# A change to a kernel

A Trainium2 kernel in Tile. Each change is traced through the code before it is run; then its result is given, and at the end why.

## The inputs

From the reference program:

~~~python
D_MODEL = 2048
BATCH = 1
SEQ = 256
DEPTH = 1
N_BRANCH = 4
BRANCH_WIDTH = 512
EPS = 1e-6
N_MOD = 6
DA_HEADS = 4
DA_QK_DIM = 64
DA_V_DIM = 128
Q_BLOCK = 128
N_BUCKETS = 32
MAX_DISTANCE = 128
ML_HEADS = 4
ML_DIM = 128
ML_CONV = 4
GLA_HEADS = 4
GLA_DK = 64
GLA_DV = 128
GLA_RANK = 16
GLA_TAU = 16.0
CHUNK = 64
S5_CH = 16
S5_GROUPS = BRANCH_WIDTH // S5_CH
S5_STATE = 64
FFN_HIDDEN = -(-(8 * D_MODEL) // (3 * 256)) * 256
DA_QK_W = DA_HEADS * 2 * DA_QK_DIM
DA_V_W = DA_HEADS * DA_V_DIM
ML_W = ML_HEADS * ML_DIM
GLA_K_W = GLA_HEADS * GLA_DK
GLA_V_W = GLA_HEADS * GLA_DV
IN_SPLITS = (DA_QK_W, DA_QK_W, DA_V_W,
             ML_W, ML_W, ML_W, ML_W, ML_HEADS, ML_HEADS,
             GLA_K_W, GLA_K_W, GLA_V_W, GLA_V_W, GLA_RANK,
             BRANCH_WIDTH)
IN_WIDTH = sum(IN_SPLITS)
kernel_name = 'hybrid_gated_parallel_mixer_trunk'
~~~

The reference program's inputs, by name, type and shape:

~~~text
x: float32 [1, 256, 2048]
c: float32 [1, 2048]
ada_w: float32 [1, 2048, 12288]
ada_b: float32 [1, 12288]
norm_g: float32 [1, 4, 2048]
w_in: float32 [1, 2048, 5656]
rel_bias: float32 [32, 4]
diff_lambda: float32 [1, 4, 64]
ml_conv: float32 [1, 4, 1024]
ml_gate_b: float32 [1, 2, 4]
gla_wa2: float32 [1, 16, 256]
gla_ba: float32 [1, 256]
s5_a_re: float32 [1, 32, 64]
s5_a_im: float32 [1, 32, 64]
s5_log_dt: float32 [1, 32]
s5_b_re: float32 [1, 32, 64, 16]
s5_b_im: float32 [1, 32, 64, 16]
s5_c_re: float32 [1, 32, 16, 64]
s5_c_im: float32 [1, 32, 16, 64]
s5_d: float32 [1, 32, 16]
s5_glu_w: float32 [1, 512, 512]
s5_glu_b: float32 [1, 512]
w_branch: float32 [1, 4, 512, 2048]
w_gate: float32 [1, 4, 2048, 2048]
b_gate: float32 [1, 4, 2048]
w_out: float32 [1, 2048, 2048]
ffn_w_in: float32 [1, 2048, 11264]
ffn_w_out: float32 [1, 5632, 2048]
~~~

## The kernel

This version passes the check below.

~~~python
import math
from contextlib import ExitStack
import numpy as np
import concourse.bass as bass
import concourse.tile as tile
from concourse import mybir
from concourse._compat import with_exitstack
F32 = mybir.dt.float32
F32R = mybir.dt.float32r
I32 = mybir.dt.int32
AF = mybir.ActivationFunctionType
ALU = mybir.AluOpType
AX = mybir.AxisListType
PSUM = bass.MemoryType.PSUM
DRAM = bass.MemoryType.DRAM
P = 128
SEQ = 256
D = 2048
NK = D // P
HID = 5632
NJ = HID // P
EPS = 1e-6
LAM_INIT = 0.8 - 0.6 * math.exp(-0.3 * 0)
ROUNDS = (4, 4, 4, 4)
CH = 1024
NB = 4
NR = 3
NF4 = 15
NA = 4
HP = 300
SER = 3
AW = (0,1)*6
NPRE = 1
AR = (0.5, 0.5, 0.5, 0.5)
AB = 1
NATIVE = ()
S5R = (0.67, 0.67, 0.67, 0.67)
NLEAD = 4
GROUPS = ("gl_r", "gl_v", "da_q", "da_k", "da_v", "s5_u", "ml_q", "ml_k", "ml_v", "ml_o", "gl_qk")
TOKEN_MAJOR = ("da_v", "ml_v", "ml_o", "gl_v", "gl_r")
NEG = -1.0e30
MAGIC = 12582912.0
TWO_PI = 2.0 * math.pi
PI_LO = 3.1415925
VP = {}
_o = 0
for _n, _w in (("ada_b", 96), ("norm_g", 64), ("b_gate", 64), ("glu_b", 4), ("s5_d", 4), ("gla_ba", 2),
               ("conv", 32), ("a_re", 16), ("a_im", 16), ("log_dt", 16), ("ml_gb", 2)):
    VP[_n] = (_o, _o + _w)
    _o += _w
VPW = _o
@with_exitstack
def trunk(ctx: ExitStack, tc: tile.TileContext, A: dict, out: bass.AP, dbg=None):
    nc = tc.nc
    ve, se, te, sy = nc.vector, nc.scalar, nc.tensor, nc.sync
    def tt(o, a, b, op):
        return ve.tensor_tensor(out=o, in0=a, in1=b, op=op)
    def ts(o, a, s1, s2, op0, op1=None):
        if op1 is None:
            return ve.tensor_scalar(out=o, in0=a, scalar1=s1, scalar2=None, op0=op0)
        return ve.tensor_scalar(out=o, in0=a, scalar1=s1, scalar2=s2, op0=op0, op1=op1)
    def stt(o, a, s, b, op0, op1, accum=None):
        return ve.scalar_tensor_tensor(out=o, in0=a, scalar=s, in1=b, op0=op0, op1=op1, accum_out=accum)
    def act(o, i, f, bias=None, scale=None, accum=None):
        kw = {}
        if bias is not None:
            kw["bias"] = bias
        if scale is not None:
            kw["scale"] = scale
        if accum is not None:
            kw["accum_out"] = accum
        return se.activation(out=o, in_=i, func=f, **kw)
    def mm(o, l, r, start, stop):
        return te.matmul(o, lhsT=l, rhs=r, start=start, stop=stop, skip_group_check=True)
    def tap(name, ap):
        if dbg is not None and name in dbg:
            sy.dma_start(dbg[name], ap)
    MUL, ADD, SUB, MAX, MIN = ALU.mult, ALU.add, ALU.subtract, ALU.max, ALU.min
    cp = ctx.enter_context(tc.tile_pool(name="cp", bufs=1))
    ring = ctx.enter_context(tc.tile_pool(name="ring", bufs=1))
    hxp = ctx.enter_context(tc.tile_pool(name="hxp", bufs=NK))
    pmm = ctx.enter_context(tc.tile_pool(name="pmm", bufs=4, space=PSUM))
    pmx = ctx.enter_context(tc.tile_pool(name="pmx", bufs=2, space=PSUM))
    ps5 = ctx.enter_context(tc.tile_pool(name="ps5", bufs=1, space=PSUM))
    def mmtile():
        return pmm.tile([P, 512], F32, name="mmt", tag="mmt")
    def mxtile():
        return pmx.tile([P, 512], F32, name="mxt", tag="mxt")
    early = [None]
    def load(src, ada=False):
        if ada and early[0] is not None:
            raw = early[0].tile([P, 2048], F32, name="raw0", tag="raw0", bufs=NA)
        else:
            raw = ring.tile([P, 2048], F32, name="raw", tag="raw", bufs=NR)
        w = src.shape[-1]
        sy.dma_start(raw[:, :w], src)
        return raw[:, :w]
    def split(raw, pool=None, nb=NB):
        pool = pool or ring
        parts = []
        for h in range(0, raw.shape[-1], CH):
            s = raw[:, h : min(h + CH, raw.shape[-1])]
            n = s.shape[-1]
            hi = pool.tile([P, CH], F32R, name="whi", tag="whi", bufs=nb)
            lo = pool.tile([P, CH], F32R, name="wlo", tag="wlo", bufs=nb)
            se.copy(hi[:, :n], s)
            tt(lo[:, :n], s, hi[:, :n].bitcast(F32), SUB)
            parts.append((hi, lo))
        def get(off, width):
            hi, lo = parts[off // CH]
            o = off % CH
            return hi[:, o : o + width], lo[:, o : o + width]
        return get
    def weights(src, pool=None, nb=NB):
        return split(load(src), pool, nb)
    cb = cp.tile([P, D], F32, name="cb")
    vp = cp.tile([P, VPW], F32, name="vp")
    ones = cp.tile([P, P], F32, name="ones")
    ve.memset(ones, 1.0)
    epst = cp.tile([P, 1], F32, name="epst")
    ve.memset(epst, EPS)
    def V(name):
        a, b = VP[name]
        return vp[:, a:b]
    mixers = ExitStack()
    f4 = mixers.enter_context(tc.tile_pool(name="f4", bufs=NF4))
    first = ExitStack()
    fp = first.enter_context(tc.tile_pool(name="fp", bufs=1))
    early[0] = fp
    def f4t(name):
        return f4.tile([P, 4, 256], F32, name=name, tag="f4")
    for q in range(2):
        t = f4t("crow").rearrange("p a b -> p (a b)")
        sy.dma_start(t[0:1, :], A["c_row"][:, q * 1024 : q * 1024 + 1024])
        for b in range(2):
            ps = mmtile()
            mm(ps, ones[0:1, :], t[0:1, b * 512 : b * 512 + 512], True, True)
            c = q * 1024 + b * 512
            act(cb[:, c : c + 512], ps, AF.Silu)
    ada = cp.tile([P, 96], F32, name="ada")
    def ada_tile(v, j):
        raw = load(A["ada"][v, j], ada=True)
        col = ada[:, v * 16 + j : v * 16 + j + 1]
        stt(raw, raw, 1.0, cb, MUL, MUL, accum=col)
        if v > 1 and j == 15:
            tt(ada[:, v * 16 : v * 16 + 16], ada[:, v * 16 : v * 16 + 16], vp[:, v * 16 : v * 16 + 16], ADD)
    todo = [(v, j) for v in (2, 3, 4) for j in range(NK)]
    def take_ada(n):
        for _ in range(n):
            if todo:
                ada_tile(*todo.pop(0))
    for j in range(NPRE):
        ada_tile(0, j)
        ada_tile(1, j)
    sy.dma_start(vp, A["vp"])
    xq = []
    for q in range(4):
        t = f4t(f"xT{q}")
        sy.dma_start(t, A["xT"][:, 4 * q : 4 * q + 4, :])
        xq.append(t)
    pss = mxtile()
    for q in range(4):
        sq = f4t("sq")
        act(sq, xq[q], AF.Square)
        for k in range(4):
            mm(pss[:, :256], ones, sq[:, k, :], q == 0 and k == 0, q == 3 and k == 3)
    rb = fp.tile([P, 256], F32, name="rb")
    act(rb, pss[:, :256], AF.Sqrt, bias=epst, scale=1.0 / D)
    ve.reciprocal(out=rb, in_=rb)
    amul = cp.tile([P, 32], F32, name="amul")
    hx = []
    def chunks():
        for j in range(NK):
            for v in range(2):
                if j >= NPRE:
                    ada_tile(v, j)
                    yield
            x = xq[j // 4][:, j % 4, :]
            tt(ada[:, j : 32 : 16], ada[:, j : 32 : 16], vp[:, j : 32 : 16], ADD)
            t = hxp.tile([P, 512], F32R, name="hx", tag="hx")
            a = amul[:, j : j + 1]
            stt(a, ada[:, 16 + j : 17 + j], 1.0, vp[:, 96 + j : 97 + j], ADD, MUL)
            stt(x, x, a, rb, MUL, MUL)
            act(x, x, AF.Identity, bias=ada[:, j : j + 1])
            se.copy(t[:, 0:256], x)
            tt(t[:, 256:512], x, t[:, 0:256].bitcast(F32), SUB)
            hx.append(t)
            yield
    chunk_steps = chunks()
    def mm3(o, whl, xhl, start, stop):
        wh, wl = whl
        mm(o, wh, xhl[:, 0:256], start, False)
        mm(o, wh, xhl[:, 256:512], False, False)
        mm(o, wl, xhl[:, 0:256], False, stop)
    def mm3t(o, whl, xhl, tok, start, stop):
        wh, wl = whl
        xh = xhl[:, tok * P : tok * P + P]
        xl = xhl[:, 256 + tok * P : 256 + tok * P + P]
        mm(o, xh, wh, start, False)
        mm(o, xh, wl, False, False)
        mm(o, xl, wh, False, stop)
    proj = {}
    held = {"gl_r": [mxtile(), mxtile()],
            "gl_v": [ps5.tile([P, 512], F32, name="hs0", tag="ys"), ps5.tile([P, 512], F32, name="hs1", tag="bu")]}
    small = cp.tile([P, 256], F32, name="small")
    def group_mm(gname, banks, get, ks, f, l):
        for b in range(2):
            if gname in TOKEN_MAJOR:
                for i, (o, k) in enumerate(ks):
                    mm3t(banks[b], get(o * 512, 512), hx[k], b, f and i == 0, l and i == len(ks) - 1)
            else:
                for n in range(2):
                    for i, (o, k) in enumerate(ks):
                        mm3(banks[b][:, n * 256 : n * 256 + 256], get(o * 512 + (2 * b + n) * P, P),
                            hx[k], f and n == 0 and i == 0, l and i == len(ks) - 1)
    def group_out(gname, banks, first):
        if first:
            proj[gname] = f4t(gname)
        flat = proj[gname].rearrange("p a b -> p (a b)")
        for b in range(2):
            dst = flat[:, b * 512 : b * 512 + 512]
            if first:
                se.copy(dst, banks[b])
            else:
                tt(dst, banks[b], dst, ADD)
    def need(j):
        while len(hx) <= j:
            next(chunk_steps)
    k0 = 0
    for r, kr in enumerate(ROUNDS):
        last = r == len(ROUNDS) - 1
        ahead = 0 if last else 3 * ROUNDS[r + 1]
        rest = GROUPS
        if r == 0:
            lead, rest = GROUPS[:NLEAD], GROUPS[NLEAD:]
            lb = {g: held[g] if g in held else [mmtile(), mmtile()] for g in lead}
            for ka in range(0, kr, 2):
                kb = min(ka + 2, kr)
                need(kb - 1)
                for g, gname in enumerate(lead):
                    get = weights(A["w_in0"][g][:, ka * 512 : kb * 512])
                    group_mm(gname, lb[gname], get, [(k - ka, k) for k in range(ka, kb)], ka == 0, kb == kr)
            for gname in lead:
                if gname not in held:
                    group_out(gname, lb[gname], True)
        need(k0 + kr - 1)
        for i, gname in enumerate(rest):
            g = GROUPS.index(gname)
            gets = [weights(A[f"w_in{r}"][g][:, c : min(c + 2048, kr * 512)]) for c in range(0, kr * 512, 2048)]
            def get(off, width):
                return gets[off // 2048](off % 2048, width)
            keep = gname in held
            banks = held[gname] if keep else [mmtile(), mmtile()]
            group_mm(gname, banks, get, [(k, k0 + k) for k in range(kr)], r == 0 or not keep, True)
            if not keep or last:
                group_out(gname, banks, r == 0 or keep)
            if last:
                take_ada(AW[i])
            for _ in range(ahead * (i + 1) // len(rest) - ahead * i // len(rest)):
                next(chunk_steps)
        get = weights(A[f"w_sm{r}"])
        bank = mmtile()
        for k in range(kr):
            mm3(bank[:, :256], get(k * P, P), hx[k0 + k], k == 0, k == kr - 1)
        if r == 0:
            se.copy(small, bank[:, :256])
        else:
            tt(small, bank[:, :256], small, ADD)
        k0 += kr
    for n in GROUPS:
        tap(n, proj[n])
    tap("small", small)
    tap("ada", ada)
    first.close()
    early[0] = None
    mt = mixers.enter_context(tc.tile_pool(name="mt", bufs=2, reuse_waits="tile"))
    def A1(shape, name):
        return mt.tile(shape, F32, name=name, tag="A1", bufs=6)
    def A2(shape, name):
        return mt.tile(shape, F32, name=name, tag="A2", bufs=5)
    ident = cp.tile([P, P], F32, name="ident")
    sy.dma_start(ident, A["ident"])
    tri = mt.tile([P, P], F32, name="tri", tag="tri", bufs=1)
    sy.dma_start(tri, A["tri"])
    biasT = f4t("biasT")
    nlam = mt.tile([P, 1], F32, name="nlam", tag="nlam", bufs=1)
    dpool = mixers.enter_context(tc.tile_pool(name="dpool", bufs=1, space=DRAM))
    otag = {}
    def otile(i, h):
        t = mt.tile([P, 256], F32, name=f"o{i}{h}", tag="o", bufs=8)
        otag[i, h] = t
        return t
    def put_o(i, src):
        for h in range(4):
            ps = mxtile()
            for tb in range(2):
                te.transpose(ps[:, tb * P : tb * P + P], src[:, tb, h * P : h * P + P], ident)
            se.copy(otile(i, h), ps[:, 0:256])
            yield
    def rms_scale(ss, n, c):
        act(ss, ss, AF.Sqrt, bias=epst[: ss.shape[0]], scale=1.0 / n)
        ve.reciprocal(out=ss, in_=ss)
        if c != 1.0:
            ts(ss, ss, c, None, MUL)
    def mixer_da():
        oh = A2([33, 384], "oh")
        sy.dma_start(oh, A["onehot"])
        rl = mt.tile([33, 4], F32, name="rl", tag="rl", bufs=1)
        sy.dma_start(rl, A["relb"])
        flip = A1([P, P], "flip")
        sy.dma_start(flip, A["flip"])
        dl = A1([P, 256], "dl")
        sy.dma_start(dl, A["dlam"].broadcast_to([P, 256]))
        ps = mxtile()
        mm(ps[:4, :384], rl, oh, True, True)
        srow = A2([4, 384], "srow")
        se.copy(srow, ps[:4, :384])
        sd = dpool.tile([4, 384], F32, name="sd")
        sy.dma_start(sd, srow)
        hank = f4t("hank")
        src = bass.AP(tensor=sd.tensor, offset=sd.offset, ap=[[1, P], [384, 4], [1, 256]])
        sy.dma_start(hank, src)
        yield
        for hp in range(2):
            ps = mxtile()
            for n in range(2):
                mm(ps[:, n * 256 : n * 256 + 256], flip, hank[:, 2 * hp + n, :], n == 0, True)
            se.copy(biasT[:, 2 * hp : 2 * hp + 2, :].rearrange("p a b -> p (a b)"), ps)
        dv = dl.rearrange("p (a b d) -> p a b d", a=2, b=2)
        pr = A1([P, 2, 64], "pr")
        tt(pr, dv[:, :, 0, :], dv[:, :, 1, :], MUL)
        d2 = mt.tile([P, 2], F32, name="d2", tag="d2", bufs=1)
        ve.tensor_reduce(out=d2, in_=pr, axis=AX.X, op=ADD)
        act(d2, d2, AF.Exp)
        tt(nlam, d2[:, 1:2], d2[:, 0:1], SUB)
        ts(nlam, nlam, LAM_INIT, None, SUB)
        tap("biasT", biasT)
        yield
        q, k, v = proj["da_q"], proj["da_k"], proj["da_v"].rearrange("p a b -> p (a b)").rearrange(
            "p (t f) -> p t f", t=2)
        ob = f4t("oda").rearrange("p a b -> p (a b)").rearrange("p (t f) -> p t f", t=2)
        ss = mt.tile([P, 8], F32, name="ssa", tag="ssa", bufs=1)
        for h in range(4):
            L = [A2([P, 384], "lg") for _ in range(2)]
            st = mt.tile([P, 12], F32, name="st", tag="st")
            for m in range(2):
                ps = mxtile()
                pr = slice(m * 64, m * 64 + 64)
                mm(ps[:, 0:P], q[pr, h, 0:P], k[pr, h, 0:P], True, True)
                mm(ps[:, P:384], q[pr, h, P:256], k[pr, h, :], False, True)
                stt(L[m][:, 0:P], ps[:, 0:P], 0.125, biasT[:, h, P:256], MUL, ADD)
                stt(L[m][:, P:384], ps[:, P:384], 0.125, biasT[:, h, :], MUL, ADD)
            yield
            for tb, js in ((0, slice(0, P)), (1, slice(P, 384))):
                for m in range(2):
                    c = 2 * tb + m
                    ve.tensor_reduce(out=st[:, c : c + 1], in_=L[m][:, js], axis=AX.X, op=MAX, negate=True)
                    act(L[m][:, js], L[m][:, js], AF.Exp, bias=st[:, c : c + 1], accum=st[:, 4 + c : 5 + c])
            ve.reciprocal(out=st[:, 8:12], in_=st[:, 4:8])
            ts(st[:, 9:12:2], st[:, 9:12:2], nlam, None, MUL)
            yield
            for tb in range(2):
                J = P * (tb + 1)
                js = slice(0, P) if tb == 0 else slice(P, 384)
                c = 8 + 2 * tb
                ts(L[0][:, js], L[0][:, js], st[:, c : c + 1], None, MUL)
                stt(L[0][:, js], L[1][:, js], st[:, c + 1 : c + 2], L[0][:, js], MUL, ADD)
                pt = mxtile()
                for jb in range(tb + 1):
                    te.transpose(pt[:, jb * P : jb * P + P], L[0][:, (tb + jb) * P : (tb + jb) * P + P], ident)
                pT = A1([P, 256], "pT")
                se.copy(pT[:, :J], pt[:, :J])
                yield
                po = mxtile()
                for jb in range(tb + 1):
                    mm(po[:, :P], pT[:, jb * P : jb * P + P], v[:, jb, h * P : h * P + P], jb == 0, jb == tb)
                o = ob[:, tb, h * P : h * P + P]
                se.copy(o, po[:, :P])
                junk = A1([P, P], "jk")
                act(junk, o, AF.Square, accum=ss[:, tb * 4 + h : tb * 4 + h + 1])
            yield
        rms_scale(ss, P, 1.0 - LAM_INIT)
        o8 = ob.rearrange("p t (h e) -> p (t h) e", h=4)
        tt(o8, o8, ss.unsqueeze(2).broadcast_to([P, 8, P]), MUL)
        tap("o_a", ob)
        yield
        yield from put_o(0, ob)
    def log_sigmoid(z, e):
        act(e, z, AF.Abs)
        act(e, e, AF.Exp, scale=-1.0)
        act(e, e, AF.Ln, bias=1.0)
        stt(z, z, 0.0, e, MIN, SUB)
    def mixer_ml():
        sel = A2([4, 4, P], "sel")
        sy.dma_start(sel, A["sel"])
        qc, kc = f4t("mlqc"), f4t("mlkc")
        for src, dst, t0 in ((proj["ml_q"], qc, 0), (proj["ml_k"], kc, 4)):
            for j in range(4):
                w = V("conv")[:, (t0 + j) * 4 : (t0 + j) * 4 + 4]
                act(dst[:, j, :], src[:, j, :], AF.Copy, scale=w[:, 3:4])
                for s in (1, 2, 3):
                    stt(dst[:, j, s:], src[:, j, : 256 - s], w[:, 3 - s : 4 - s], dst[:, j, s:], MUL, ADD)
                yield
            act(dst, dst, AF.Silu)
            yield
        so = proj["ml_o"]
        act(so, so, AF.Sigmoid)
        ps = mxtile()
        mm(ps[:4, 0:256], ident[:, 0:4], small, True, True)
        mm(ps[:4, 256:512], ident[:, 4:8], small, False, True)
        gb = V("ml_gb")
        u = A1([4, 256], "mlu")
        lf = A1([4, 256], "mlf")
        act(u, ps[:4, 0:256], AF.Identity, bias=gb[:4, 0:1])
        act(lf, ps[:4, 256:512], AF.Identity, bias=gb[:4, 1:2])
        log_sigmoid(lf, A1([4, 256], "mle"))
        yield
        cm = A1([4, 256], "mcm")
        Bc = A1([4, 256], "mB")
        zr4 = A1([4, 256], "mz")
        ve.memset(zr4, 0.0)
        ve.tensor_tensor_scan(out=Bc, data0=zr4, data1=lf, initial=0.0, op0=ADD, op1=ADD)
        tt(u, u, Bc, SUB)
        ve.tensor_tensor_scan(out=cm, data0=zr4, data1=u, initial=0.0, op0=ADD, op1=MAX)
        tt(Bc, Bc, cm, ADD)
        act(Bc, Bc, AF.Exp, scale=-1.0)
        yield
        psc = mxtile()
        for b in range(2):
            mm(psc[:, b * 4 : b * 4 + 4], u[:, b * P : b * P + P], ident[:4, 0:4], b == 0, True)
        for b in range(2):
            mm(psc[:, 8 + b * 4 : 12 + b * 4], Bc[:, b * P : b * P + P], ident[:4, 0:4], False, True)
        col = mt.tile([P, 16], F32, name="mcol", tag="mcol", bufs=1)
        se.copy(col, psc[:, 0:16])
        yield
        v = proj["ml_v"].rearrange("p a b -> p (a b)").rearrange("p (t f) -> p t f", t=2)
        sov = so.rearrange("p a b -> p (a b)").rearrange("p (t f) -> p t f", t=2)
        ob = f4t("oml").rearrange("p a b -> p (a b)").rearrange("p (t f) -> p t f", t=2)
        trib = tri.unsqueeze(1).broadcast_to([P, 4, P])
        for hp in range(2):
            pb = mxtile()
            for n in range(2):
                mm(pb[:, n * 256 : n * 256 + 256], sel[:, 2 * hp + n, :], cm, n == 0, True)
            M = A2([P, 4, P], "mM")
            tt(M, pb.rearrange("p (a b) -> p a b", b=P), trib, ADD)
            E = []
            for n in range(2):
                h = 2 * hp + n
                e = A2([P, 384], "mE")
                act(e[:, 0:128], M[:, 2 * n, :], AF.Exp, bias=col[:, h : h + 1])
                act(e[:, 128:256], pb[:, n * 256 + 128 : n * 256 + 256], AF.Exp, bias=col[:, h : h + 1])
                act(e[:, 256:384], M[:, 2 * n + 1, :], AF.Exp, bias=col[:, 4 + h : 5 + h])
                E.append(e)
            yield
            for n in range(2):
                h = 2 * hp + n
                e = E[n]
                ps = mxtile()
                mm(ps[:, 0:256], kc[:, h, 0:P], qc[:, h, :], True, True)
                mm(ps[:, 256:384], kc[:, h, P:256], qc[:, h, P:256], False, True)
                stt(e, ps[:, 0:384], float(P) ** -0.5, e, MUL, MUL)
                yield
                nm = mxtile().rearrange("p (t f) -> p t f", t=2)
                hs = slice(h * P, h * P + P)
                mm(nm[:, 0, 0:P], e[:, 0:128], v[:, 0, hs], True, True)
                mm(nm[:, 0, P : P + 1], e[:, 0:128], ones[:, 0:1], False, True)
                mm(nm[:, 1, 0:P], e[:, 128:256], v[:, 0, hs], False, False)
                mm(nm[:, 1, 0:P], e[:, 256:384], v[:, 1, hs], False, True)
                mm(nm[:, 1, P : P + 1], e[:, 128:256], ones[:, 0:1], False, False)
                mm(nm[:, 1, P : P + 1], e[:, 256:384], ones[:, 0:1], False, True)
                dn = mt.tile([P, 2], F32, name="mdn", tag="mdn")
                act(dn, nm[:, :, P], AF.Abs)
                tt(dn, dn, col[:, 8 + h : 16 : 4], MAX)
                ve.reciprocal(out=dn, in_=dn)
                for tb in range(2):
                    stt(ob[:, tb, hs], nm[:, tb, 0:P], dn[:, tb : tb + 1], sov[:, tb, hs], MUL, MUL)
                yield
        tap("o_b", ob)
        yield from put_o(1, ob)
    def mixer_gl():
        act(proj["gl_r"], proj["gl_r"], AF.Silu)
        wa = A1([P, 256], "wa")
        sy.dma_start(wa, A["wa2"])
        masks = f4t("gmask").rearrange("p a b -> p (a b)").rearrange("p (l j) -> p l j", l=8)
        sy.dma_start(masks, A["gmask"])
        ps = mxtile()
        for n in range(2):
            mm(ps[:, n * 256 : n * 256 + 256], wa[:, n * P : n * P + P], small, n == 0, True)
        z = A2([P, 512], "gz")
        for n in range(2):
            act(z[:, n * 256 : n * 256 + 256], ps[:, n * 256 : n * 256 + 256], AF.Identity,
                bias=V("gla_ba")[:, n : n + 1])
        log_sigmoid(z, A2([P, 512], "gle"))
        yield
        bc = A2([P, 512], "gbc")
        zero = A1([P, 256], "gzero")
        ve.memset(zero, 0.0)
        for n in range(2):
            ve.tensor_tensor_scan(out=bc[:, n * 256 : n * 256 + 256], data0=zero,
                                  data1=z[:, n * 256 : n * 256 + 256], initial=0.0, op0=ADD, op1=ADD)
        qk = proj["gl_qk"].rearrange("p a b -> p (a b)")
        v = proj["gl_v"].rearrange("p a b -> p (a b)").rearrange("p (t f) -> p t f", t=2)
        att = f4t("gatt").rearrange("p a b -> p (a b)").rearrange("p (r h j) -> p r h j", r=2, h=4)
        ve.memset(att, 0.0)
        atx = A2([P, 2, 2, P], "gatx")
        yield
        def products(ks, qs, L):
            w = P if L in (0, P) else P // 2
            for par in range(2):
                ps = mxtile()[:, : 4 * w].rearrange("p (h j) -> p h j", j=w)
                pr = slice(par * 64, par * 64 + 64)
                if L == P:
                    for hh in range(2):
                        mm(ps[:, hh, :], ks[pr, hh * 256 : hh * 256 + P], qs[pr, hh * P : hh * P + P], hh == 0, True)
                    se.copy(atx[:, par], ps[:, 0:2, :])
                    continue
                for c in range(4):
                    mm(ps[:, c, :], ks[pr, c * P : c * P + P], qs[pr, c * w : c * w + w], c == 0, True)
                o, m = att[:, par], masks[:, 6 - int(math.log2(L)) if L else 7, :]
                if L:
                    o = o.rearrange("p h (n l) -> p h n l", l=2 * L)[:, :, :, L:]
                    m = m.rearrange("p (n l) -> p n l", l=2 * L)[:, :, L:]
                    ps = ps.rearrange("p h (n l) -> p h n l", l=L)
                m = m.bitcast(I32).unsqueeze(1)
                ve.copy_predicated(out=o, mask=m.broadcast_to([P, 4] + list(m.shape[2:])), data=ps)
        products(qk[:, 512:1024], qk[:, 0:512], 0)
        yield
        for L in (128, 64, 32, 16, 8, 4, 2, 1):
            E = A2([P, 512], "gE")
            bv, ev, qv, kv = (t.rearrange("p (n l) -> p n l", l=2 * L)
                              for t in (bc, E, qk[:, 0:512], qk[:, 512:1024]))
            tt(ev, bv, bv[:, :, L - 1 : L].broadcast_to([P, 256 // L, 2 * L]), SUB)
            act(ev[:, :, L:], ev[:, :, L:], AF.Exp, scale=1.0 / 16.0)
            act(ev[:, :, :L], ev[:, :, :L], AF.Exp, scale=-1.0 / 16.0)
            qe = A1([P, 256], "gqe")
            tt(qe.rearrange("p (n l) -> p n l", l=L), qv[:, :, L:], ev[:, :, L:], MUL)
            tt(ev[:, :, :L], kv[:, :, :L], ev[:, :, :L], MUL)
            yield
            products(E, qe, L)
            yield
        ob = f4t("ogl").rearrange("p a b -> p (a b)").rearrange("p (t f) -> p t f", t=2)
        rr = proj["gl_r"].rearrange("p a b -> p (a b)").rearrange("p (t f) -> p t f", t=2)
        for tb in range(2):
            ps = mxtile()
            for h in range(4):
                hs = slice(h * P, h * P + P)
                mm(ps[:, hs], att[:, h % 2, (h // 2) * 2 + tb, :], v[:, tb, hs], h == 0, tb == 0)
                if tb == 1:
                    mm(ps[:, hs], atx[:, h % 2, h // 2, :], v[:, 0, hs], False, True)
            ss = mt.tile([P, 4], F32, name="gss", tag="gss")
            for h in range(4):
                junk = A1([P, P], "jk")
                act(junk, ps[:, h * P : h * P + P], AF.Square, scale=0.125, accum=ss[:, h : h + 1])
            rms_scale(ss, P, 0.125)
            for h in range(4):
                hs = slice(h * P, h * P + P)
                stt(ob[:, tb, hs], ps[:, hs], ss[:, h : h + 1], rr[:, tb, hs], MUL, MUL)
            yield
        tap("o_c", ob)
        yield from put_o(2, ob)
    def mixer_s5():
        sp = mt.tile([P, 20, 16], F32, name="sp", tag="sp", bufs=1)
        are, aim, ldt = V("a_re"), V("a_im"), V("log_dt")
        (dt, mag, th, k_, r_, si, co, t0, t1, den, nr, ni, fr, fi, ph, pl, t2, t3) = (sp[:, i, :] for i in range(18))
        act(dt, ldt, AF.Exp)
        tt(mag, dt, are, MUL)
        act(mag, mag, AF.Exp)
        tt(th, dt, aim, MUL)
        ts(k_, th, 1.0 / TWO_PI, MAGIC, MUL, ADD)
        ts(k_, k_, MAGIC, None, SUB)
        c1 = 6.28125
        c2 = float(np.array(int(np.float32(TWO_PI - c1).view(np.int32)) & ~0xFFF, np.int32).view(np.float32))
        c3 = TWO_PI - c1 - c2
        stt(r_, k_, -c1, th, MUL, ADD)
        stt(r_, k_, -c2, r_, MUL, ADD)
        stt(r_, k_, -c3, r_, MUL, ADD)
        ts(r_, r_, PI_LO, -PI_LO, MIN, MAX)
        act(si, r_, AF.Sin)
        act(t0, r_, AF.Abs)
        hp = mt.tile([P, 1], F32, name="hp", tag="hp", bufs=1)
        ve.memset(hp, math.pi / 2)
        act(co, t0, AF.Sin, bias=hp, scale=-1.0)
        yield
        ts(ph, r_, 1.0 / TWO_PI, 192.0, MUL, ADD)
        ts(ph, ph, 192.0, None, SUB)
        stt(pl, ph, -c1, r_, MUL, ADD)
        stt(pl, ph, -c2, pl, MUL, ADD)
        stt(pl, ph, -c3, pl, MUL, ADD)
        ts(pl, pl, 1.0 / TWO_PI, None, MUL)
        stt(nr, co, 1.0, mag, MUL, MUL)
        ts(nr, nr, -1.0, None, ADD)
        tt(ni, si, mag, MUL)
        tt(den, are, are, MUL)
        tt(t0, aim, aim, MUL)
        tt(den, den, t0, ADD)
        ve.reciprocal(out=den, in_=den)
        tt(fr, nr, are, MUL)
        tt(t0, ni, aim, MUL)
        tt(fr, fr, t0, ADD)
        tt(fr, fr, den, MUL)
        tt(fi, ni, are, MUL)
        tt(t0, nr, aim, MUL)
        tt(fi, fi, t0, SUB)
        tt(fi, fi, den, MUL)
        yield
        iota = mt.tile([P, 256], F32, name="iota", tag="iota", bufs=1)
        sy.dma_start(iota, A["iota"])
        u = proj["s5_u"]
        z = u
        def sbt(shape, name):
            return mt.tile(shape, F32, name=name, tag="sb", bufs=5)
        for n in range(4):
            bd = sbt([P, 2, 4, 32], "bd")
            sy.dma_start(bd, A["s5_b"][:, :, 4 * n : 4 * n + 4, :])
            cd = sbt([P, 2, 4, 32], "cd")
            sy.dma_start(cd, A["s5_c"][:, :, 4 * n : 4 * n + 4, :])
            ts(cd[:, 1], cd[:, 1], -1.0, None, MUL)
            frb = fr[:, 4 * n : 4 * n + 4].unsqueeze(2).broadcast_to([P, 4, 32])
            fib = fi[:, 4 * n : 4 * n + 4].unsqueeze(2).broadcast_to([P, 4, 32])
            ba = sbt([P, 2, 4, 32], "ba")
            bb = sbt([P, 2, 4, 32], "bb")
            for c in range(2):
                tt(ba[:, c], bd[:, c], frb, MUL)
                tt(bb[:, c], bd[:, 1 - c], fib, MUL)
            tt(ba[:, 0], ba[:, 0], bb[:, 0], SUB)
            tt(ba[:, 1], ba[:, 1], bb[:, 1], ADD)
            bbT = sbt([P, 2, P], "bbT")
            pb = ps5.tile([P, 2, 256], F32, name="bu", tag="bu")
            for c in range(2):
                te.transpose(pb[:, c, 0:P], ba[:, c].rearrange("p t f -> p (t f)"), ident)
            se.copy(bbT, pb[:, :, 0:P])
            yield
            ys = ps5.tile([P, 256], F32, name="ys", tag="ys")
            for ii in range(4):
                i = 4 * n + ii
                rows = slice(ii * 32, ii * 32 + 32)
                cs = mt.tile([P, 2, 256], F32, name="cs", tag="cs")
                fx = mt.tile([P, 256], F32, name="fx", tag="fx", bufs=1)
                ts(fx, iota, ph[:, i : i + 1], MAGIC, MUL, ADD)
                ts(fx, fx, MAGIC, None, SUB)
                stt(fx, iota, ph[:, i : i + 1], fx, MUL, SUB)
                stt(fx, iota, pl[:, i : i + 1], fx, MUL, ADD)
                ts(fx, fx, 0.5, -0.5, MIN, MAX)
                act(cs[:, 1], fx, AF.Sin, scale=2 * PI_LO)
                act(fx, fx, AF.Abs)
                act(cs[:, 0], fx, AF.Sin, bias=hp, scale=-2 * PI_LO)
                if i == 0:
                    tap("cs0", cs)
                bu = ps5.tile([P, 2, 256], F32, name="bu", tag="bu")
                for c in range(2):
                    mm(bu[:, c, :], bbT[rows, c, :], u[rows, n, :], c == 0, True)
                Cb = cs[:, 0:1, :].broadcast_to([P, 2, 256])
                Sb = cs[:, 1:2, :].broadcast_to([P, 2, 256])
                pc = mt.tile([P, 2, 256], F32, name="pc", tag="s5w", bufs=4)
                pq = mt.tile([P, 2, 256], F32, name="pq", tag="s5w", bufs=4)
                tt(pc, bu, Cb, MUL)
                tt(pq, bu, Sb, MUL)
                tt(pc[:, 0], pc[:, 0], pq[:, 1], ADD)
                tt(pc[:, 1], pc[:, 1], pq[:, 0], SUB)
                zz = mt.tile([P, 2, 256], F32, name="zz", tag="s5w", bufs=4)
                mg = mag[:, i : i + 1].broadcast_to([P, 256])
                for c in range(2):
                    ve.tensor_tensor_scan(out=zz[:, c, :], data0=mg, data1=pc[:, c, :], initial=0.0,
                                          op0=MUL, op1=ADD)
                yield
                xc = mt.tile([P, 2, 256], F32, name="xc", tag="s5w", bufs=4)
                xs = mt.tile([P, 2, 256], F32, name="xs", tag="s5w", bufs=4)
                tt(xc, zz, Cb, MUL)
                tt(xs, zz, Sb, MUL)
                tt(xc[:, 0], xc[:, 0], xs[:, 1], SUB)
                tt(xc[:, 1], xc[:, 1], xs[:, 0], ADD)
                for c in range(2):
                    mm(ys[rows, :], cd[:, c, ii, :], xc[:, c, :], c == 0, c == 1)
                yield
            stt(z[:, n, :], u[:, n, :], V("s5_d")[:, n : n + 1], ys, MUL, ADD)
            tap(f"y{n}", z[:, n, :])
            act(z[:, n, :], z[:, n, :], AF.Gelu_apprx_tanh)
            yield
        gw = load(A["glu_w"])
        for n in range(4):
            pg = mxtile()
            for k in range(4):
                mm(pg[:, :256], gw[:, k * 512 + n * P : k * 512 + n * P + P], z[:, k, :], k == 0, k == 3)
            sg = mt.tile([P, 256], F32, name="sg", tag="fx", bufs=1)
            act(sg, pg[:, :256], AF.Sigmoid, bias=V("glu_b")[:, n : n + 1])
            tt(otile(3, n), sg, z[:, n, :], MUL)
            yield
    done = [0]
    adacc = [0]
    sig = {}
    def gate_unit(i, n):
        if n % 4 == 0:
            sig[i, n // 4] = f4t(f"sig{i}{n // 4}")
        get = weights(A["w_gate"][i, n])
        if n % 2 == 0:
            gate_unit.bank = mmtile()
        bank = gate_unit.bank[:, (n % 2) * 256 : (n % 2) * 256 + 256]
        for k in range(NK):
            mm3(bank, get(k * P, P), hx[k], k == 0 and n % 2 == 0, k == NK - 1)
        act(sig[i, n // 4][:, n % 4, :], bank, AF.Identity, bias=V("b_gate")[:, i * 16 + n : i * 16 + n + 1])
        if n == NK - 1:
            for q in range(4):
                act(sig[i, q], sig[i, q], AF.Sigmoid)
    merged = []
    osplit = {}
    def branch_unit(i, ng):
        native = i in NATIVE
        if native:
            raw = load(A["w_branch"][i, ng])
        else:
            if ng == 0:
                for k in range(4):
                    tag, n = ("s5w", 4) if i == 3 else ("A2", 5)
                    t = mt.tile([P, 512], F32R, name="os", tag=tag, bufs=n)
                    se.copy(t[:, 0:256], otag[i, k])
                    tt(t[:, 256:512], otag[i, k], t[:, 0:256].bitcast(F32), SUB)
                    osplit[i, k] = t
            get = weights(A["w_branch"][i, ng])
        take_ada(AB)
        for b in range(2):
            bank = mmtile()
            for n in range(2):
                for k in range(4):
                    c = k * 512 + (2 * b + n) * P
                    o = bank[:, n * 256 : n * 256 + 256]
                    f = n == 0 and k == 0
                    if native:
                        mm(o, raw[:, c : c + P], otag[i, k], f, k == 3)
                    else:
                        mm3(o, get(c, P), osplit[i, k], f, k == 3)
            s = sig[i, ng].rearrange("p a b -> p (a b)")[:, b * 512 : b * 512 + 512]
            tt(s, bank, s, MUL)
            if i > 0:
                m = sig[0, ng].rearrange("p a b -> p (a b)")[:, b * 512 : b * 512 + 512]
                tt(m, m, s, ADD)
            if i == 3:
                for n in range(2):
                    t = hxp.tile([P, 512], F32R, name="mx", tag="hx")
                    merged.append(t)
                    mv = m[:, n * 256 : n * 256 + 256]
                    se.copy(t[:, 0:256], mv)
                    tt(t[:, 256:512], mv, t[:, 0:256].bitcast(F32), SUB)
    def chain(*gs):
        for g in gs:
            yield from g
    serial, s5 = chain(mixer_da(), mixer_ml(), mixer_gl()), mixer_s5()
    def drive(g, steps):
        for _ in range(steps):
            if next(g, "end") == "end":
                return
    def until(g, i):
        while (i, 3) not in otag:
            next(g)
    def gates(i):
        for n in range(NK):
            gate_unit(i, n)
            drive(serial, SER)
            done[0] += S5R[i]
            while done[0] >= 1:
                done[0] -= 1
                drive(s5, 1)
            adacc[0] += AR[i]
            while adacc[0] >= 1:
                adacc[0] -= 1
                take_ada(1)
    gates(0)
    gates(1)
    until(serial, 1)
    for i in range(2):
        for ng in range(4):
            branch_unit(i, ng)
    gates(2)
    until(serial, 2)
    for ng in range(4):
        branch_unit(2, ng)
    gates(3)
    until(s5, 3)
    for ng in range(4):
        branch_unit(3, ng)
    for i in range(4):
        tap(f"mg{i}", sig[0, i])
    mixers.close()
    late = ctx.enter_context(tc.tile_pool(name="late", bufs=1, reuse_waits="tile"))
    x1 = []
    for tok in range(2):
        x1.append(late.tile([P, D], F32, name=f"x1_{tok}"))
    rowd = ctx.enter_context(tc.tile_pool(name="rowd", bufs=2, space=DRAM))
    def gate_row(v, gidx):
        g = cp.tile([P, 16], F32, name=f"gcol{v}")
        tt(g, ada[:, v * 16 : v * 16 + 16], V("norm_g")[:, gidx * 16 : gidx * 16 + 16], MUL)
        ps = mxtile()
        te.transpose(ps[:16, :P], g, ident)
        gt = cp.tile([16, P], F32, name=f"grow{v}", tag="grow")
        se.copy(gt, ps[:16, :P])
        row = rowd.tile([16, P], F32, name=f"rowd{v}", tag="rowd")
        sy.dma_start(row, gt)
        return row.rearrange("a b -> (a b)").unsqueeze(0)
    hid_stack = ExitStack()
    mid = hid_stack.enter_context(tc.tile_pool(name="mid", bufs=1, reuse_waits="tile"))
    gm = mid.tile([P, D], F32, name="gm")
    sy.dma_start(gm, gate_row(2, 1).broadcast_to([P, D]))
    mixt = [mid.tile([P, D], F32, name=f"mixt{tok}") for tok in range(2)]
    def sqsum(src, dst):
        j = mid.tile([P, 512], F32, name="sqj", tag="sqj", bufs=1)
        act(j, src, AF.Square, accum=dst)
    def token_major(src, xhl, nkq, cg, out_fn, ahead=1, pool=None, nb=NB):
        banks = [mmtile(), mmtile()]
        kq = 0
        while kq < nkq:
            n = ahead if kq == nkq - ahead else 1
            take_ada(1)
            gets = [weights(src[cg, kq + i], pool, nb) for i in range(n)]
            for tok in range(2):
                for i in range(n):
                    for k in range(4):
                        mm3t(banks[tok], gets[i](k * 512, 512), xhl[4 * (kq + i) + k], tok,
                             kq + i == 0 and k == 0, kq + i == nkq - 1 and k == 3)
                if kq + n == nkq:
                    out_fn(tok, banks[tok])
            kq += n
    st1 = [mid.tile([P, 12], F32, name=f"st1_{tok}") for tok in range(2)]
    h2 = []
    def residual(tok):
        st = st1[tok]
        ve.tensor_reduce(out=st[:, 4:5], in_=st[:, 0:4], axis=AX.X, op=ADD)
        rms_scale(st[:, 4:5], D, 1.0)
        for q in range(4):
            cs_ = slice(q * 512, q * 512 + 512)
            stt(x1[tok][:, cs_], mixt[tok][:, cs_], st[:, 4:5], x1[tok][:, cs_], MUL, ADD)
            act(mixt[tok][:, cs_], x1[tok][:, cs_], AF.Square, accum=st[:, 5 + q : 6 + q])
        ve.tensor_reduce(out=st[:, 9:10], in_=st[:, 5:9], axis=AX.X, op=ADD)
        rms_scale(st[:, 9:10], D, 1.0)
        tap(f"x1_{tok}", x1[tok])
    def second_norm(tok):
        st = st1[tok]
        for q in range(4):
            cs_ = slice(q * 512, q * 512 + 512)
            ts(mixt[tok][:, cs_], x1[tok][:, cs_], st[:, 9:10], None, MUL)
            ps = mxtile()
            for i in range(4):
                te.transpose(ps[:, i * P : i * P + P], mixt[tok][:, (4 * q + i) * P : (4 * q + i) * P + P], ident)
            for i in range(4):
                j = 4 * q + i
                if tok == 0:
                    h2.append(hxp.tile([P, 512], F32R, name=f"h2_{j}", tag="hx"))
                hf = mid.tile([P, P], F32, name="hf2", tag="hf2", bufs=2)
                ts(hf, ps[:, i * P : i * P + P], amul[:, 16 + j : 17 + j], ada[:, 48 + j : 49 + j], MUL, ADD)
                hi = h2[j][:, tok * P : tok * P + P]
                se.copy(hi, hf)
                tt(h2[j][:, 256 + tok * P : 256 + tok * P + P], hf, hi.bitcast(F32), SUB)
    def mix_out(cg):
        cs_ = slice(cg * 512, cg * 512 + 512)
        def f(tok, bank):
            if cg < 3:
                sqsum(bank, st1[tok][:, cg : cg + 1])
                tt(mixt[tok][:, cs_], bank, gm[:, cs_], MUL)
                return
            with tc.high_priority(offset=HP * tok):
                sqsum(bank, st1[tok][:, cg : cg + 1])
                tt(mixt[tok][:, cs_], bank, gm[:, cs_], MUL)
                residual(tok)
            second_norm(tok)
        return f
    for cg in range(4):
        if cg in (1, 2):
            sy.dma_start(x1[cg - 1], A["x_tok"][cg - 1])
        if cg < 3:
            token_major(A["w_out"], merged, 4, cg, mix_out(cg))
        else:
            take_ada(len(todo))
            stt(amul[:, 16:32], ada[:, 64:80], 1.0, vp[:, 96 + 32 : 96 + 48], ADD, MUL)
            token_major(A["w_out"], merged, 4, cg, mix_out(cg), 4, mid, 8)
        if cg == 0:
            act(st1[0][:, 11:12], st1[0][:, 0:1], AF.Sqrt)
    hid_stack.close()
    hp_ = ctx.enter_context(tc.tile_pool(name="hp", bufs=1, reuse_waits="tile"))
    hid = []
    for j in range(NJ):
        bank = mmtile()
        gets = [weights(A["ffn_in"][j, s]) for s in range(2)]
        order = [(k, s) for s in range(2) for k in range(NK)] if j else [(k, s) for k in range(NK) for s in range(2)]
        for k, s in order:
            mm3(bank[:, s * 256 : s * 256 + 256], gets[s](k * P, P), h2[k], s == 0 and k == 0, k == NK - 1)
        sa = hp_.tile([P, 256], F32, name="sa", tag="sa", bufs=2)
        act(sa, bank[:, 0:256], AF.Silu)
        tt(sa, bank[:, 256:512], sa, MUL)
        t = hp_.tile([P, 512], F32R, name=f"hid{j}")
        se.copy(t[:, 0:256], sa)
        tt(t[:, 256:512], sa, t[:, 0:256].bitcast(F32), SUB)
        hid.append(t)
        if j % 2 == 0 and j // 2 < NK:
            ada_tile(5, j // 2)
    grow = gate_row(5, 3)
    gf = []
    for q in range(4):
        t = hxp.tile([P, 512], F32, name="gf", tag="hx")
        sy.dma_start(t, grow[:, q * 512 : q * 512 + 512].broadcast_to([P, 512]))
        gf.append(t)
    st2 = [cp.tile([P, 6], F32, name=f"st2_{tok}") for tok in range(2)]
    yt = {}
    def ffn_out(cg):
        def f(tok, bank):
            jt = hxp.tile([P, 512], F32, name="jt", tag="hx")
            act(jt, bank, AF.Square, accum=st2[tok][:, cg : cg + 1])
            y = hxp.tile([P, 512], F32, name="yt", tag="hx")
            tt(y, bank, gf[cg], MUL)
            yt[tok, cg] = y
        return f
    for cg in range(4):
        token_major(A["ffn_out"], hid, NJ // 4, cg, ffn_out(cg), 2 if cg == 3 else 1)
        if cg == 0:
            act(st2[0][:, 5:6], st2[0][:, 0:1], AF.Sqrt)
    for tok in range(2):
        rs = st2[tok][:, 4:5]
        ve.tensor_reduce(out=rs, in_=st2[tok][:, 0:4], axis=AX.X, op=ADD)
        rms_scale(rs, D, 1.0)
        for cg in range(4):
            xs = x1[tok][:, cg * 512 : cg * 512 + 512]
            stt(xs, yt[tok, cg], rs, xs, MUL, ADD)
            (sy if cg % 2 == 0 else se).dma_start(out[tok, :, cg * 512 : cg * 512 + 512], xs)
def layout(i):
    f = np.float32
    c_ = np.ascontiguousarray
    a = {}
    x = np.asarray(i["x"], f)[0]
    a["x_tok"] = c_(x.reshape(2, P, D))
    a["xT"] = c_(x.T.reshape(NK, P, SEQ).transpose(1, 0, 2))
    a["c_row"] = c_(np.asarray(i["c"], f).reshape(1, D))
    a["ada"] = c_(np.asarray(i["ada_w"], f)[0].T.reshape(6, NK, P, D))
    def fm(v, n):
        return np.asarray(v, f).reshape(n, P).T
    def st(v):
        return np.asarray(v, f).reshape(16, P).T
    vp = np.zeros((P, VPW), f)
    def put(name, arr):
        s, e = VP[name]
        vp[: arr.shape[0], s:e] = arr
    put("ada_b", fm(i["ada_b"], 96))
    put("norm_g", fm(i["norm_g"], 64))
    put("b_gate", fm(i["b_gate"], 64))
    put("glu_b", fm(i["s5_glu_b"], 4))
    put("s5_d", fm(i["s5_d"], 4))
    put("gla_ba", fm(i["gla_ba"], 2))
    put("conv", np.asarray(i["ml_conv"], f)[0].reshape(4, 8, P).transpose(2, 1, 0).reshape(P, 32))
    put("a_re", st(i["s5_a_re"]))
    put("a_im", st(i["s5_a_im"]))
    put("log_dt", st(np.repeat(np.asarray(i["s5_log_dt"], f).reshape(32, 1), 64, axis=1)))
    put("ml_gb", np.asarray(i["ml_gate_b"], f)[0].T)
    a["vp"] = vp
    w = np.asarray(i["w_in"], f)[0]
    start = {"da_q": 0, "da_k": 512, "da_v": 1024, "ml_q": 1536, "ml_k": 2048, "ml_v": 2560, "ml_o": 3072,
             "gl_qk": 3592, "gl_v": 4104, "gl_r": 4616, "s5_u": 5144}
    sm = np.zeros((D, P), f)
    sm[:, 0:8] = w[:, 3584:3592]
    sm[:, 8:24] = w[:, 5128:5144]
    k0 = 0
    for r, kr in enumerate(ROUNDS):
        rows = slice(k0 * P, (k0 + kr) * P)
        a[f"w_in{r}"] = np.stack([w[rows, start[g] : start[g] + 512].reshape(kr, P, 512).transpose(1, 0, 2)
                                  .reshape(P, kr * 512) for g in GROUPS])
        a[f"w_sm{r}"] = c_(sm[rows].reshape(kr, P, P).transpose(1, 0, 2).reshape(P, kr * P))
        k0 += kr
    a["w_gate"] = c_(np.asarray(i["w_gate"], f)[0].reshape(4, NK, P, NK, P).transpose(0, 3, 2, 1, 4)
                     .reshape(4, NK, P, D))
    a["w_branch"] = c_(np.asarray(i["w_branch"], f)[0].reshape(4, 4, P, 4, 512).transpose(0, 3, 2, 1, 4)
                       .reshape(4, 4, P, D))
    a["w_out"] = c_(np.asarray(i["w_out"], f)[0].reshape(4, 4, P, 4, 512).transpose(3, 0, 2, 1, 4)
                    .reshape(4, 4, P, D))
    a["ffn_in"] = c_(np.asarray(i["ffn_w_in"], f)[0].reshape(NK, P, 2, NJ, P).transpose(3, 2, 1, 0, 4)
                     .reshape(NJ, 2, P, D))
    a["ffn_out"] = c_(np.asarray(i["ffn_w_out"], f)[0].reshape(11, 4, P, 4, 512).transpose(3, 0, 2, 1, 4)
                      .reshape(4, 11, P, D))
    a["glu_w"] = c_(np.asarray(i["s5_glu_w"], f)[0].reshape(4, P, 512).transpose(1, 0, 2).reshape(P, D))
    wa = np.zeros((P, 256), f)
    wa[8:24] = np.asarray(i["gla_wa2"], f)[0]
    a["wa2"] = wa
    a["dlam"] = c_(np.asarray(i["diff_lambda"], f).reshape(1, 256))
    a["relb"] = np.concatenate([np.asarray(i["rel_bias"], f), np.full((1, 4), NEG, f)])
    def bd(v, chan_first):
        v = np.asarray(v, f)[0]
        v = v.transpose(0, 2, 1) if chan_first else v
        o = np.zeros((P, 16, 32), f)
        for t in range(16):
            for g in range(2):
                o[g * 64 : g * 64 + 64, t, g * 16 : g * 16 + 16] = v[2 * t + g]
        return o
    a["s5_b"] = np.stack([bd(i["s5_b_re"], False), bd(i["s5_b_im"], False)], axis=1)
    a["s5_c"] = np.stack([bd(i["s5_c_re"], True), bd(i["s5_c_im"], True)], axis=1)
    a["ident"] = np.eye(P, dtype=f)
    a["flip"] = c_(np.eye(P, dtype=f)[::-1])
    jj, tt_ = np.meshgrid(np.arange(P), np.arange(P), indexing="ij")
    a["tri"] = np.where(jj <= tt_, 0.0, NEG).astype(f)
    gm = np.zeros((P, 8, P), f)
    for li, L in enumerate((64, 32, 16, 8, 4, 2, 1)):
        gm[:, li, :] = ((jj < tt_) & (jj // (2 * L) == tt_ // (2 * L)) & (jj // L != tt_ // L)).astype(f)
    gm[:, 7, :] = np.eye(P, dtype=f)
    a["gmask"] = gm
    sel = np.zeros((4, 4, P), f)
    for h in range(4):
        sel[h, h, :] = -1.0
    a["sel"] = sel
    n = 255 - np.arange(384)
    nf = np.maximum(n, 1).astype(f)
    big = 16 + (np.log(nf / f(16)) / f(math.log(8.0)) * f(16)).astype(np.int32)
    bucket = np.where(n < 16, n, np.minimum(big, 31))
    oh = np.zeros((33, 384), f)
    for m in range(384):
        oh[32 if n[m] < 0 else bucket[m], m] = 1.0
    a["onehot"] = oh
    a["iota"] = np.broadcast_to(np.arange(256, dtype=f), (P, 256)).copy()
    return a
def kernel(**inputs):
    import concourse.bacc as _bacc
    from concourse.bass_utils import run_bass_kernel_spmd as _run
    nc = _bacc.Bacc("TRN2", target_bir_lowering=False, num_devices=1)
    host = layout(inputs)
    arrays, aps = {}, {}
    for name, arr in host.items():
        arrays[f"in_{name}"] = arr
        aps[name] = nc.dram_tensor(f"in_{name}", arr.shape, F32, kind="ExternalInput").ap()
    out = nc.dram_tensor("out_x", (2, P, D), F32, kind="ExternalOutput").ap()
    with tile.TileContext(nc) as tc:
        trunk(tc, aps, out)
    r = _run(nc, [arrays], core_ids=[0])
    return r.results[0]["out_x"].reshape(1, SEQ, D)
~~~

## The check

Each version is built for the chip and then run in the instruction-level simulator with its race detector on. The run must end, and the outputs must be finite and agree with the reference within bounds. A version can fail by a data race, a semaphore race, a deadlock, NaN or inf, wrong values, a read of memory that it has not written, or a refusal by the build. The simulator fills memory that was never written with NaN and refuses most reads of bytes that still belong to an earlier tile. Tile gives a tile its slot at its first write; tiles of one tag take their slots in the order in which the code first writes them, while other ready work may be reordered; a deadlock over slots is found when the kernel is built.

## Change 1, to the kernel above

~~~diff
--- before.py
+++ after.py
@@ -28,8 +28,16 @@
 NF4 = 15
 NA = 4
 HP = 300
+WP = 0
+BA1 = 6
+BA2 = 5
+BO = 6
+BSB = 5
+BCS = 2
+ACH = 1024
+VCH = 1024
 SER = 3
-AW = (0,1)*6
+AW = (0, 1) * 6
 NPRE = 1
 AR = (0.5, 0.5, 0.5, 0.5)
 AB = 1
@@ -103,8 +111,13 @@
             n = s.shape[-1]
             hi = pool.tile([P, CH], F32R, name="whi", tag="whi", bufs=nb)
             lo = pool.tile([P, CH], F32R, name="wlo", tag="wlo", bufs=nb)
-            se.copy(hi[:, :n], s)
-            tt(lo[:, :n], s, hi[:, :n].bitcast(F32), SUB)
+            with tc.high_priority(offset=WP):
+                for c in range(0, n, ACH):
+                    e = min(c + ACH, n)
+                    se.copy(hi[:, c:e], s[:, c:e])
+                for c in range(0, n, VCH):
+                    e = min(c + VCH, n)
+                    tt(lo[:, c:e], s[:, c:e], hi[:, c:e].bitcast(F32), SUB)
             parts.append((hi, lo))
         def get(off, width):
             hi, lo = parts[off // CH]
@@ -275,9 +288,9 @@
     early[0] = None
     mt = mixers.enter_context(tc.tile_pool(name="mt", bufs=2, reuse_waits="tile"))
     def A1(shape, name):
-        return mt.tile(shape, F32, name=name, tag="A1", bufs=6)
+        return mt.tile(shape, F32, name=name, tag="A1", bufs=BA1)
     def A2(shape, name):
-        return mt.tile(shape, F32, name=name, tag="A2", bufs=5)
+        return mt.tile(shape, F32, name=name, tag="A2", bufs=BA2)
     ident = cp.tile([P, P], F32, name="ident")
     sy.dma_start(ident, A["ident"])
     tri = mt.tile([P, P], F32, name="tri", tag="tri", bufs=1)
@@ -287,7 +300,7 @@
     dpool = mixers.enter_context(tc.tile_pool(name="dpool", bufs=1, space=DRAM))
     otag = {}
     def otile(i, h):
-        t = mt.tile([P, 256], F32, name=f"o{i}{h}", tag="o", bufs=8)
+        t = mt.tile([P, 256], F32, name=f"o{i}{h}", tag="o", bufs=BO)
         otag[i, h] = t
         return t
     def put_o(i, src):
@@ -608,7 +621,7 @@
         u = proj["s5_u"]
         z = u
         def sbt(shape, name):
-            return mt.tile(shape, F32, name=name, tag="sb", bufs=5)
+            return mt.tile(shape, F32, name=name, tag="sb", bufs=BSB)
         for n in range(4):
             bd = sbt([P, 2, 4, 32], "bd")
             sy.dma_start(bd, A["s5_b"][:, :, 4 * n : 4 * n + 4, :])
@@ -634,7 +647,7 @@
             for ii in range(4):
                 i = 4 * n + ii
                 rows = slice(ii * 32, ii * 32 + 32)
-                cs = mt.tile([P, 2, 256], F32, name="cs", tag="cs")
+                cs = mt.tile([P, 2, 256], F32, name="cs", tag="cs", bufs=BCS)
                 fx = mt.tile([P, 256], F32, name="fx", tag="fx", bufs=1)
                 ts(fx, iota, ph[:, i : i + 1], MAGIC, MUL, ADD)
                 ts(fx, fx, MAGIC, None, SUB)
@@ -710,7 +723,7 @@
         else:
             if ng == 0:
                 for k in range(4):
-                    tag, n = ("s5w", 4) if i == 3 else ("A2", 5)
+                    tag, n = ("s5w", 4) if i == 3 else ("A2", BA2)
                     t = mt.tile([P, 512], F32R, name="os", tag=tag, bufs=n)
                     se.copy(t[:, 0:256], otag[i, k])
                     tt(t[:, 256:512], otag[i, k], t[:, 0:256].bitcast(F32), SUB)
@@ -869,7 +882,7 @@
         else:
             take_ada(len(todo))
             stt(amul[:, 16:32], ada[:, 64:80], 1.0, vp[:, 96 + 32 : 96 + 48], ADD, MUL)
-            token_major(A["w_out"], merged, 4, cg, mix_out(cg), 4, mid, 8)
+            token_major(A["w_out"], merged, 4, cg, mix_out(cg), 4, mid, 8192 // CH)
         if cg == 0:
             act(st1[0][:, 11:12], st1[0][:, 0:1], AF.Sqrt)
     hid_stack.close()
~~~

### Trace

**Step 1. The hunks in order.**
- Constants: `WP = 0`, `BA1 = 6`, `BA2 = 5`, `BO = 6`, `BSB = 5`, `BCS = 2`, `ACH = 1024`, `VCH = 1024`. `AW` changes only in spacing.
- `split`: the hi copy and the lo subtract become loops under `tc.high_priority(offset=WP)`. Tags `whi` and `wlo`.
- `A1`, `A2`: the counts come from `BA1`, `BA2`.
- `otile`: tag `o` goes from `bufs=8` to `bufs=BO`.
- `sbt`: the count comes from `BSB`.
- `cs`: gets `bufs=BCS`.
- `branch_unit`: the A2 count comes from `BA2`.
- - Last `token_major` of `w_out`: `8` becomes `8192 // CH`.

**Step 2. The split loops.** Does the chunking leave columns out? `n` is at most CH = 1024, so `range(0, n, 1024)` gives one trip, c = 0 and e = n. For n = 512 (`w_sm`), e = min(1024, 512) = 512. The operands are `hi[:, 0:n]` and `s[:, 0:n]`, the same bytes as before, on ScalarE and VectorE in SBUF. The loops sit inside the `h` loop, and `c`, `e` are local names. The offset is 0. Nothing here alters data.

**Step 3. Counts that keep their value.** A1 stays 6, A2 stays 5 in both places that name it, and sb stays 5. `cs` took the pool's `bufs=2` and now gets 2. `8192 // 1024` is 8. All the new names are module constants defined before `trunk` runs.

**Step 4. Tag `o`, the one real change.** Each tile is [128, 256] fp32, 1 KiB per partition, so the pool shrinks by 2 KiB and space is no concern. Who writes: `se.copy(otile(i, h), ps[:, 0:256])` in `put_o`, and the `tt` in the S5 tail. Who reads: with `NATIVE = ()`, only `se.copy(t[:, 0:256], otag[i, k])` and the following `tt`, traced in `branch_unit(i, 0)`. So o00 keeps its slot until those two instructions of `branch_unit(0, 0)` have run.

**Step 5. How far does the serial chain get before `branch_unit(0, 0)` is traced?** Yields are counted by hand.
- `mixer_da`: 2 at the start, 5 for each of four heads = 20, 1 after `tap("o_a", ob)`, 4 in `put_o(0)`. Sum 27.
- `mixer_ml`: convolutions 2 × (4 + 1) = 10, then 1, 1, 1, then per `hp` 1 + 2 × 2 = 5, twice = 10. That is 23, plus 4 in `put_o(1)`. Sum 27, running total 54.
- `mixer_gl`: 3, then 8 levels × 2 = 16, then 2, then 4 in `put_o(2)`. Sum 25, running total 79.

`gates(0)` and `gates(1)` make 32 units at `SER` = 3, or 96 steps. The first unit covers steps 1-3. Unit 18 covers steps 52-54, unit 19 steps 55-57, and unit 27 reaches the end of the chain. `until(serial, 1)` adds nothing. Thus all of `mixer_gl` is traced before `branch_unit(0, 0)`.

**Step 6. Slots of tag `o` by hand.** Steps 24-27 first-write o00 to o03: four slots. Steps 51 and 52 write o10 and o11: six slots, all full. Step 53 wants o12. With six slots it needs one of the first six released, and each of those has a reader inside `branch_unit(0, 0)` or `branch_unit(1, 0)`. With eight slots o12 and o13 fit, and the first to wait would be o20 at step 76.

**Step 7. Is that wait harmless, since other ready work may be reordered?** The question is whether the copies in `branch_unit(0, 0)` can overtake the o12 write. They write `os` tiles with `tag, n = ("A2", BA2)`. Tiles of one tag are first written in code order, so the first `os` tile must come after every A2 tile of `mixer_gl`: `gz`, `gle`, `gbc`, `gatx` and eight `gE`.

**Step 8. Can `gz` be written while o12 waits?** `gz` is first written by `act(z[:, ...], ps[:, ...], AF.Identity, ...)`, where `ps` is an `mxtile()`. `pmx` has `bufs=2`. In `put_o(1)`, h = 2 transposes into one mxt slot, and its only release is the blocked copy into o12. For h = 3, the transpose takes the other mxt slot, whose release is the copy into o13, behind o12 in tag order. Both slots are then held. The next mxt tile is the one for `mm(ps[:, ...], wa[:, ...], small, ...)` in `mixer_gl`, and it gets no slot. Hence `gz` is not written.

**Step 9. The cycle.** The o12 copy waits for a slot of o00..o11. Their release waits for the `os` copies. Those wait for the A2 tiles of `mixer_gl` in tag order. `gz` waits for an mxt slot, and the mxt slots wait for the o12 and o13 copies. Could another user of the tags break it? S5 by then has had about 21 steps (0.67 × 32) and reaches no `pg` mxtile, since its first 42 steps use `ps5`, `sb`, `s5w`, `cs` and `fx`. It reads no `o` tile either. No tile outside the chain frees one.

**Step 10. Does the same reasoning condemn eight slots?** With eight, o20 at step 76 waits. Its transposes and those for o21 hold the two mxt slots, but every A2 tile of `mixer_gl` is already written and consumed. The `os` copies then get A2 slots, `branch_unit` uses `mmtile()`, o00 is released, and o20 proceeds. The cycle is absent there, so the count in step 5 agrees with a passing base.

**Step 11. Remaining places.** `hs0`, `bu` and the `late` and `mid` pools are untouched. No new operand form appears, so no engine rule is at stake.

**Step 12. Weighing.** The only behavioural change is tag `o` from 8 to 6. It closes a slot cycle through tags `o`, `A2` and `mxt` that no reordering within the tag rule escapes. The forecast is a deadlock reported while the kernel is built, before any data is computed.

Verdict before the run: it deadlocks (chance of passing: 4 in 100).

### Result

The version deadlocked.

~~~text
DeadlockException: Deadlock detected!
Tile o12_4401 (needed by I-4402, InstTensorCopy from kernel.py::311) is waiting for a slot of tag 'o' of pool 'mt' (bufs=6); all of that tag's slots are held by o00_3494, o01_3571, o02_3576, o03_3581, o10_4324, o11_4396.
Tile mxt_4478 (needed by I-4479, InstMatmult from kernel.py::82) is waiting for a slot of tag 'mxt' (without tag= or offset=, a tile's tag is its name) of pool 'pmx' (bufs=2); all of that tag's slots are held by mxt_4398, mxt_4403.
Tile whi_5679 (needed by I-5681, InstTensorCopy from kernel.py::117) is waiting for a slot of tag 'whi' (without tag= or offset=, a tile's tag is its name) of pool 'ring' (bufs=4); all of that tag's slots are held by whi_5449, whi_5453, whi_5593, whi_5597.
Tile raw_5817 (needed by I-5818, InstDMACopy from kernel.py::104) is waiting for a slot of tag 'raw' (without tag= or offset=, a tile's tag is its name) of pool 'ring' (bufs=3); all of that tag's slots are held by raw_5677, raw_5742, raw_5807.
If the tiles on a line above must be live at the same time, raise bufs= for their tag or give some of them another tag.
  line 1035, in kernel: with tile.TileContext(nc) as tc:
~~~

## Why change 1 failed

Another version passed the same check. Against the failing version:

~~~diff
--- before.py
+++ after.py
@@ -29,11 +29,12 @@
 NA = 4
 HP = 300
 WP = 0
-BA1 = 6
-BA2 = 5
-BO = 6
-BSB = 5
-BCS = 2
+NX = 1
+BA1 = 4
+BA2 = 4
+BO = 8
+BSB = 4
+BCS = 1
 ACH = 1024
 VCH = 1024
 SER = 3
@@ -103,14 +104,17 @@
         w = src.shape[-1]
         sy.dma_start(raw[:, :w], src)
         return raw[:, :w]
+    wide, turn = [None], [0]
     def split(raw, pool=None, nb=NB):
-        pool = pool or ring
         parts = []
         for h in range(0, raw.shape[-1], CH):
             s = raw[:, h : min(h + CH, raw.shape[-1])]
             n = s.shape[-1]
-            hi = pool.tile([P, CH], F32R, name="whi", tag="whi", bufs=nb)
-            lo = pool.tile([P, CH], F32R, name="wlo", tag="wlo", bufs=nb)
+            turn[0] += 1
+            more = pool is None and wide[0] is not None and turn[0] % (NB + NX) >= NB
+            p, bufs = (wide[0], NX) if more else (pool or ring, nb)
+            hi = p.tile([P, CH], F32R, name="whi", tag="whi", bufs=bufs)
+            lo = p.tile([P, CH], F32R, name="wlo", tag="wlo", bufs=bufs)
             with tc.high_priority(offset=WP):
                 for c in range(0, n, ACH):
                     e = min(c + ACH, n)
@@ -137,6 +141,8 @@
         return vp[:, a:b]
     mixers = ExitStack()
     f4 = mixers.enter_context(tc.tile_pool(name="f4", bufs=NF4))
+    if NX:
+        wide[0] = mixers.enter_context(tc.tile_pool(name="wide", bufs=NX))
     first = ExitStack()
     fp = first.enter_context(tc.tile_pool(name="fp", bufs=1))
     early[0] = fp
@@ -792,6 +798,7 @@
         branch_unit(3, ng)
     for i in range(4):
         tap(f"mg{i}", sig[0, i])
+    wide[0] = None
     mixers.close()
     late = ctx.enter_context(tc.tile_pool(name="late", bufs=1, reuse_waits="tile"))
     x1 = []
~~~

The change cuts tag `o` from `bufs=8` to `BO = 6`. `put_o(0, ob)` fills o00 to o03 and `put_o(1, ob)` writes o10 and o11, so o12 finds all six held, as the message's first line lists.

Their only readers are the `os` copies and the subtracts that follow them at `ng == 0` in `branch_unit`, traced after `gates(1)` and `until(serial, 1)`. By then all of `mixer_gl` is traced. The `os` tiles share tag "A2" with `gz` and its followers, and tiles of one tag are first written in code order, so they come behind `gz`. `gz` needs the `mxtile()` of the `wa` product. Both `pmx` slots (mxt_4398, mxt_4403) likely hold the transposes for o12 and o13, whose copies cannot run. That closes the cycle. The A2 link is read from the code; the message does not print it. The whi and raw lines are likely the weight stream stalled behind it.

The deciding rule is tag order of first writes, which comes from the stated check, plus slots held until the last reader; the message confirms the held slots.

`BO = 8` cures it: o12 and o13 fit. The diff also lowers `BA1`, `BA2`, `BSB` and `BCS` and adds the `wide` pool, but none of these gives tag `o`, "A2" or `mxt` another slot. The first wait is then o20, after the `mixer_gl` A2 tiles' uses, so the `os` copies can run. Eight slots also protected the earlier passing kernel.

On a chip. The build stops while the instructions are being ordered, so no program exists and nothing reaches a chip.

The trace in hindsight. Steps 6 to 9 decided it: six slots full at serial step 52, o12 blocked at step 53, both mxt slots held, `gz` unwritten, the `os` copies behind it. The recount agrees: 27, 27 and 25 yields give 54 and 79, unit 18 covers steps 52 to 54, and S5 has 21 of its first 42 steps.

The result settles the blocked tile, its six holders and the mxt wait of steps 8 and 9. The A2 link of step 7 stays likely, as no line of the message names it. Step 10's claim that eight slots free the chain fits both passing versions.

To carry over. When a change lowers `bufs` for a tag whose readers are traced much later, count the tiles first written before the first reader, then check whether that reader's own tag and the shared PSUM slots wait behind the blocked write.
